# A change to a kernel

A Trainium2 kernel in raw Bass. Each change is traced through the code before it is run; then its result is given, and at the end why.

## The inputs

From the reference program:

~~~python
D_MODEL = 1024
BATCH = 1
SEQ = 128
DEPTH = 2
DEC_BATCH = 1
DEC_SEQ = 256
PAST_LEN = 128
GRID_W = 64
MOD_CHUNKS = 6
EPS = 1e-6
POOL_WIDTH = D_MODEL // 2
POOL_GROUPS = 4
POOL_GROUP_W = POOL_WIDTH // POOL_GROUPS
POOL_WINDOWS = (2, 4, 8, 16)
N_Q_HEADS = 8
N_KV_HEADS = 2
GQA_GROUP = N_Q_HEADS // N_KV_HEADS
HEAD_DIM = 64
ATTN_WIDTH = N_Q_HEADS * HEAD_DIM
KV_WIDTH = N_KV_HEADS * HEAD_DIM
WINDOW = 128
BLOCK = 128
ROPE_BASE = 10000.0
ATTN_SCALE = HEAD_DIM ** -0.5
SSD_HEADS = 16
SSD_HEADDIM = 64
SSD_INNER = SSD_HEADS * SSD_HEADDIM
SSD_GROUPS = 2
HEADS_PER_GROUP = SSD_HEADS // SSD_GROUPS
D_STATE = 128
CONV_W = 5
CHUNK = 128
CONV_CH = SSD_INNER + 2 * SSD_GROUPS * D_STATE
N_BRANCH = 3
D_FF = 4 * D_MODEL
IN_SIZES = (POOL_WIDTH, ATTN_WIDTH, KV_WIDTH, KV_WIDTH, SSD_INNER, CONV_CH, 2 * SSD_HEADS, N_BRANCH * D_MODEL)
IN_COLS = sum(IN_SIZES)
kernel_name = "hybrid_pool_swa_ssd_prefix_dit_step"
~~~

The reference program's inputs, by name, type and shape:

~~~text
x_prompt: float32 [1, 128, 1024]
x_sample: float32 [1, 256, 1024]
cache_k: float32 [1, 2, 128, 2, 64]
cache_v: float32 [1, 2, 128, 2, 64]
state_ssd: float32 [1, 2, 2, 16, 64, 128]
c: float32 [1, 1024]
c_ctx: float32 [1024]
w_mod: float32 [2, 1024, 6144]
b_mod: float32 [2, 6144]
norm1_g: float32 [2, 1024]
norm2_g: float32 [2, 1024]
w_in: float32 [2, 1024, 6944]
pool_w: float32 [2, 4, 128, 128]
pool_scale: float32 [2, 512]
w_pool_o: float32 [2, 512, 1024]
q_norm_g: float32 [2, 64]
k_norm_g: float32 [2, 64]
attn_sink: float32 [2, 8]
w_attn_o: float32 [2, 512, 1024]
conv_w: float32 [2, 5, 1536]
conv_b: float32 [2, 1536]
dt_bias: float32 [2, 2, 16]
a_log: float32 [2, 2, 16]
d_skip: float32 [2, 16]
ssd_norm_g: float32 [2, 1024]
w_ssd_o: float32 [2, 1024, 1024]
w_out: float32 [2, 1024, 1024]
w_mlp1: float32 [2, 1024, 4096]
w_mlp2: float32 [2, 4096, 1024]
~~~

## The kernel

This version passes the check below. Parts that the changes do not touch are left out, as marked.

~~~python
from contextlib import ExitStack
import numpy as np
import concourse.bass as bass
from concourse import mybir
F32 = mybir.dt.float32
F32R = mybir.dt.float32r
ALU = mybir.AluOpType
ACT = mybir.ActivationFunctionType
AX_X = mybir.AxisListType.X
P = 128
D = 1024
KT = D // P
DEPTH = 2
CTX = 128
LAT = 256
T = CTX + LAT
# ... lines 17 to 37 left out
CVW = CTX + 2 + LAT
PPW = 8 + CTX + 8 + LAT + 8
SEG = ((0, CTX), (CTX, T))
# ... lines 41 to 47 left out
    def run(l, name, n, first=0):
# ... lines 49 to 69 left out
ORDER = unit_order()
UNIT = {u: n for n, u in enumerate(ORDER)}
RAW = 8
WS = 4
STEP_ENDS, LOADS, SPLIT = [], [], []
# ... lines 75 to 81 left out
SPLIT_AT = {u: n for n, u in enumerate(SPLIT)}
def tile_banks():
    banks, used = {}, {0: None, 1: None, 2: None, 3: None}
    lru = [0, 1, 2, 3]
    def claim(tile, among=(0, 1, 2, 3)):
        b = next(x for x in lru if x in among)
        lru.remove(b)
        lru.append(b)
        banks[tile] = (b, used[b])
        used[b] = tile
# ... lines 92 to 117 left out
BANKS = tile_banks()
# ... lines 119 to 160 left out
def backbone_step(nc, consts, x_prompt, x_sample, cache_k, cache_v, state_ssd, c, c_ctx, w_mod, b_mod, norm1_g,
# ... lines 162 to 184 left out
    with ExitStack() as ctx:
        def sb(name, shape, dt=F32):
            return ctx.enter_context(nc.sbuf_tensor(name, shape, dt))
        def sb_two_types(name, name_r, shape):
            offset = (nc.sbuf_base + 31) // 32 * 32
            return sb(name, shape), nc.alloc_sbuf_tensor_at(name_r, shape, F32R, offset=offset)
        def sem(name):
            return ctx.enter_context(nc.semaphore(name))
        slots = [sb_two_types(f"raw{i}", f"wlo{i}", [P, 1024]) for i in range(RAW)]
        raw, wlo = [r[:] for r, _ in slots], [w[:] for _, w in slots]
# ... lines 195 to 204 stand in the diff
        blo += [lo[:] for _, lo in gate2_blo]
        arena_g = sb("arena_g", [P, 4 * T + KT * T])
        arena_s = sb("arena_s", [P, 7680])
        xbuf = sb("xbuf", [P, TT, INNER])
        bc_cm = sb("bc_cm", [P, 4, CVW])
        b_tm = sb("b_tm", [P, TT, 2 * P])
        cbs = sb("cbs", [P, TT, P])
        cst = sb("cst", [P, CONST_COLS])
        tri_r = sb("tri_r", [P, 2, P], F32R)
        mask_r = sb("mask_r", [P, 3, P], F32R)
        tb = sb("tb", [P, 4, 392])
        rows_a = sb("rows_a", [100, P])
        rows_b = sb("rows_b", [48, P])
        pcols = sb("pcol", [P, DEPTH, 148])
        pw = sb("pw", [P, 4, P])
        bcast = sb("bcast", [P, 216])
        kvc = sb("kvc", [P, 2, P])
        modcs = sb("modc", [P, DEPTH, 48, 2])
        coefs = sb("coef", [P, DEPTH, 2, KT, 2])
        csil = sb("csil", [P, 2, KT])
        c4 = sb("c4", [P, KT * 60])
        dts = sb("dts", [P, 14, TT * 2 * SH])
# ... lines 227 to 230 left out
        small = sb("small", [P, 112])
        bank = [ctx.enter_context(nc.psum_tensor(f"bank{i}", [P, 512], F32)) for i in range(4)]
        seg_ps = ctx.enter_context(nc.psum_tensor("seg_ps", [P, 2, 512], F32))
        y_ps = ctx.enter_context(nc.psum_tensor("y_ps", [P, 2, 512], F32))
        aux = y_ps[:, 1, :]
        ybank = y_ps[:, 0, :]
# ... lines 237 to 242 left out
        comb, eps = const("comb"), const("eps")
        tri = (upper, lower)
        qkT_at = (seg_ps[:, 0, :], seg_ps[:, 1, :], ybank, aux, seg_ps[:, 0, :])
        crow = arena_s[0:16, 0:P]
        modrow = arena_s[:, 4096 + 4 * PPW:4096 + 4 * PPW + 512]
        gate = [arena_g[:, k * T:(k + 1) * T] for k in range(4)]
        merged = arena_g[:, 4 * T:].rearrange("p (k t) -> p k t", k=KT)
# ... lines 250 to 252 left out
        ew = arena_s[:, 0:2048].rearrange("p (b h i) -> p b h i", b=2, h=HG)
        dtx = arena_s[:, 2048:3072].rearrange("p (d n) -> p d n", d=2)
        dtxd = arena_s[:, 3072:4096].rearrange("p (d n) -> p d n", d=2)
        st = arena_s[:, 4096:6144].rearrange("p (d n) -> p d n", d=4)
        stage = arena_s[:, 6144:7680].rearrange("p (d n) -> p d n", d=3)
        qT = arena_s[:, 0:1536].rearrange("p (h t) -> p h t", h=4)
        kT = arena_s[:, 1536:2560].rearrange("p (h t) -> p h t", h=2)
        prob = arena_s[:, 2560:3328].rearrange("p (h t) -> p h t", h=2)
        kdup = arena_s[:, 2560:3584].rearrange("p (n c) -> p n c", n=4)
        probT = arena_s[:, 3328:4096].rearrange("p (h t) -> p h t", h=2)
        pu = arena_s[:, 4096:4096 + 4 * PPW].rearrange("p (g t) -> p g t", g=4)
# ... lines 264 to 269 stand in the diff
            return (pcol[:, 0:60].rearrange("p (w j) -> p w j", w=CONV_W), pcol[:, 60:72], pcol[:, 72:80], pcol[:, 80:88],
                    pcol[:, 88:92], pcol[:, 92:100], pcol[:, 100:148])
        qg, kg, sink = bcast[:, 0:64], bcast[:, 64:128], bcast[:, 128:136]
        dtb, alog, dskip = bcast[:, 136:168], bcast[:, 168:200], bcast[:, 200:216]
        (dtr, dtv, dta, dte, dtw, dtl, dtm, dtd, dtf, adt, acs, eac, etot, wdec) = [dts[:, i] for i in range(14)]
        nsink, nmax, nbias, sadd, sexp = (small[:, 0:8], small[:, 8:10], small[:, 10:12], small[:, 12:14],
                                          small[:, 14:16])
# ... lines 277 to 282 stand in the diff
                                                               sem("column_loaded"))
        tri_ready, ctrans, csil_ready, c4_ready = (sem("tri_ready"), sem("ctrans"), sem("csil_ready"),
                                                              sem("c4_ready"))
# ... lines 286 to 288 left out
        modrow_ready, modcol_done, modc_ready = sem("modrow_ready"), sem("modcol_done"), sem("modc_ready")
        t_ready, h_hi, h_ready = sem("t_ready"), sem("h_hi"), sem("h_ready")
        x_wo, x_mlp = sem("x_wo"), sem("x_mlp")
# ... lines 292 to 310 left out
                                                            sem("ydiag_done"), sem("y_free"))
        state_loaded, state_staged, state_out = sem("state_loaded"), sem("state_staged"), sem("state_out")
        zs_ready, yz_ready, ysq_ready, yn_ready, ytrans, ssd_hi, ssd_ready = (sem("zs_ready"), sem("yz_ready"),
# ... lines 314 to 320 stand in the diff
        kv_out, out_staged, out_stored, ytm_done = sem("kv_out"), sem("out_staged"), sem("out_stored"), sem("ytm_done")
        dve_link, pool_link, kvd_ready, act_free = sem("dve_link"), sem("pool_link"), sem("kvd_ready"), sem("act_free")
        block = ctx.enter_context(nc.Block())
        def step_end(l, name, i, m=None):
            u = UNIT[l, name, i]
            return STEP_ENDS[u] if m is None else STEP_ENDS[u] - STEPS_OF.get(name, 2) + m + 1
        def split_end(l, name, i):
            u = UNIT[l, name, i]
            return min(len([v for v in SPLIT if v <= u]) - 1 + WS, len([v for v in SPLIT if v <= u + RAW - 2]))
        def freed(tile):
            l, name, i = tile
            if name == "kvd":
# ... lines 333 to 346 left out
                return pmix_ready, l * 4 + i + 1
            if name == "z":
                return zs_ready, l * 6 + i + 1
# ... lines 350 to 356 stand in the diff
        @block.sync
        def _(sp):
            sp.dma_start(cst[:], consts).then_inc(const_loaded, 16)
# ... lines 360 to 363 left out
            def issue(l, name, i, src, width):
                u = UNIT[l, name, i]
# ... lines 366 to 370 left out
            def wide(l, name, i, w, k0, c0):
                issue(l, name, i, w[k0:k0 + 256, c0:c0 + 512], 512)
            def tall(l, name, i, w, k0, c0):
                issue(l, name, i, w[k0:k0 + 512, c0:c0 + 256], 256)
            def mod(l, name, i):
                wide(l, name, i, w_mod_r, l * D + (i % 4) * 256, (i // 4 + (4 if name == "mod2" else 0)) * 512)
# ... lines 377 to 404 left out
            for l in range(DEPTH):
# ... lines 406 to 480 left out
                for j in range(64):
                    q, b, kh = j // 16, (j % 8) // 2, j % 2
# ... lines 483 to 488 left out
            sp.wait_ge(state_out, DEPTH * 64)
            sp.wait_ge(kv_out, DEPTH * 32)
# ... lines 491 to 495 left out
        def _(pe):
# ... lines 497 to 499 left out
            for k in range(KT):
                if k >= 4:
                    pe.wait_ge(x_mlp, k - 3)
                for t in range(TT):
                    last = nc.tensor.transpose(bank[k % 4][:, tm_cols(t)], xbuf[:, t, tm_cols(k)], ident)
                last.then_inc(xtrans, 1)
            pe.wait_ge(x_mlp, KT)
# ... lines 507 to 509 left out
            for l in range(DEPTH):
                def claim(tile):
                    b, before = BANKS[tile]
                    if before is not None:
                        signal, value = freed(before)
                        pe.wait_ge(signal, value)
                    return bank[b]
# ... lines 517 to 527 stand in the diff
                            ins = nc.tensor.matmul(dst, ul[:, k, tm_cols(m)], hi[k0 + k], start=False, stop=last and k == 3)
                        ins.then_inc(gemm_step, 1)
                def gemm_tm(name, i, cols):
                    kq = i % 4
                    uh, ul = (w.rearrange("p (k n) -> p k n", k=2)[:, :, 0:cols] for w in halves(UNIT[l, name, i]))
                    for t in range(TT):
                        tile = (l, name, 3 * (i // 4) + t)
                        dst = (claim(tile) if kq == 0 else bank[BANKS[tile][0]])[:, 0:cols]
                        for k in range(2):
                            a = 2 * kq + k
                            nc.tensor.matmul(dst, ahi[a][:, tm_cols(t)], uh[:, k, :], start=kq == 0 and k == 0, stop=False)
                            nc.tensor.matmul(dst, alo[a][:, tm_cols(t)], uh[:, k, :], start=False, stop=False)
                            ins = nc.tensor.matmul(dst, ahi[a][:, tm_cols(t)], ul[:, k, :], start=False, stop=kq == 3 and k == 1)
                        ins.then_inc(gemm_step, 1)
                def gemm_mod(of, name, i):
                    n, kq = i // 4, i % 4
                    u = UNIT[of, name, i]
# ... lines 545 to 547 left out
                    else:
                        dst = (claim((of, name, 0)) if i == 0 else bank[BANKS[of, name, 0][0]])[:]
# ... lines 550 to 567 left out
                def stats(of, norm, k_range):
                    for k in k_range:
                        pe.wait_ge(sq_ready, (of * 2 + norm) * KT + k + 1)
                        nc.tensor.matmul(ybank[:, 0:T], ones, tb[:, k % 2, 0:T], start=k == 0, stop=k == KT - 1)\
                            .then_inc(sq_used, 1)
# ... lines 573 to 585 left out
                for kq in range(4):
                    pe.wait_ge(h_ready, l * 2 * KT + 2 * kq + 2)
# ... lines 588 to 697 left out
                pe.wait_ge(modc_ready, l * 2 + 2)
# ... lines 699 to 803 left out
                for i in range(4):
                    gemm_cm("gsb", i, ahi, alo, 4 * (i % 2), i % 2 == 0, i % 2 == 1)
# ... lines 806 to 808 left out
                spare = (seg_ps[:, 0, :], seg_ps[:, 1, :], ybank, aux)
# ... lines 810 to 815 left out
                for b in range(4):
                    for kh in range(2):
                        if b == 0:
                            pe.wait_ge(ssd_ready, l * KT + 4 * kh + 4)
                        gemm_cm("so", 2 * b + kh, ahi, alo, 4 * kh, kh == 0, kh == 1)
                for b in range(4):
                    for kh in range(2):
                        if b == 0:
                            pe.wait_ge(m_ready, l * KT + 4 * kh + 4)
# ... lines 825 to 844 stand in the diff
                            gemm_cm("mlp", 16 * q + j, bhi, blo, 4 * kh, kh == 0, kh == 1)
                        if later and 16 * q + j in MOD_AT:
                            gemm_mod(l + 1, *later[MOD_AT[16 * q + j]])
                        if l + 1 < DEPTH and (q, j) == (0, 3):
                            row_transposes(l + 1)
                        if l + 1 < DEPTH and (q, j) == (1, 1):
                            mod_columns(l + 1, 0)
                        if l + 1 < DEPTH and q == 3 and j in (11, 13, 15):
                            stats(l + 1, 0, (j - 11, j - 10))
                if l + 1 < DEPTH:
                    stats(l + 1, 0, (6, 7))
            pe.wait_ge(x_mlp, (DEPTH * 4 + 1) * KT)
            for k in range(KT):
                if k >= 4:
                    pe.wait_ge(out_staged, k - 3)
                for t in range(TT):
                    ins = nc.tensor.transpose(bank[k % 4][:, tm_cols(t)], xT[:, k, tm_cols(t)], ident)
                ins.then_inc(ytm_done, 1)
        @block.scalar
        def _(act):
            act.wait_ge(const_loaded, 48)
            nc.scalar.copy(tri_r[:], cst[:, CONST["upper"][0]:CONST["lower"][1]].rearrange("p (s n) -> p s n", s=2))\
                .then_inc(tri_ready, 1)
            for n, name in enumerate(("ident", "mask1", "mask2")):
                nc.scalar.copy(mask_r[:, n, :], const(name)).then_inc(tri_ready, 1)
# ... lines 870 to 876 left out
            def weights_to(end):
                while split[0] < end:
                    n = split[0]
                    u = SPLIT[n]
                    act.wait_ge(raw_loaded[u % RAW], LOADS[u])
                    if n >= WS:
                        act.wait_ge(gemm_step, STEP_ENDS[SPLIT[n - WS]])
                    src, dst = raw[u % RAW], whi[:, n % WS, :]
                    if ORDER[u][1] == "kvd":
                        src, dst = (w.rearrange("p (k n) -> p k n", k=2)[:, :, 0:KVD_COLS] for w in (src, dst))
                    nc.scalar.copy(dst, src).then_inc(hi_ready, 1)
                    split[0] += 1
            for l in range(DEPTH):
                convw, convb, n1col, n2col, pscol, ssdcol, bmcol = columns(l)
                def ahead(name, i):
                    weights_to(split_end(l, name, i))
                def done(name, i, m=None, of=l):
                    act.wait_ge(gemm_step, step_end(of, name, i, m))
                def squares(of, norm, k):
                    if norm == 0:
                        act.wait_ge(x_mlp, of * 4 * KT + k + 1)
                    else:
                        act.wait_ge(x_wo, of * KT + k + 1)
# ... lines 900 to 912 stand in the diff
                    if of == 0 and part == 1:
                        act.wait_ge(pooled_ready, 4)
                    if of * 2 + part:
                        act.wait_ge(modcol_done, of * 2 + part)
                    src = seg_ps[:, part, :] if of else bank[BANKS[of, name, 0][0]][:]
                    nc.scalar.copy(modrow, src).then_inc(modrow_ready, 1)
# ... lines 919 to 939 stand in the diff
                for t in range(TT):
                    done("kvd", 3, t)
                    src = bank[BANKS[l, "kvd", t][0]]
                    nc.scalar.copy(qk[:, t, 512:640], src[:, 0:128])
                    nc.scalar.copy(val[:, t, :], src[:, 128:256]).then_inc(qkv_ready, 1)
                    nc.scalar.copy(dtr[:, t * 32:t * 32 + 32], src[:, 256:KVD_COLS]).then_inc(kvd_ready, 1)
                ahead("q", 3)
                for t in range(TT):
                    done("q", 3, t)
                    nc.scalar.copy(qk[:, t, 0:512], bank[BANKS[l, "q", t][0]][:]).then_inc(qkv_ready, 1)
                def conv_in(b):
                    ahead("xbc", 2 * b + 1)
                    for m in range(2):
                        j = 2 * b + m
                        done("xbc", 2 * b + 1, m)
                        if j >= 2:
                            act.wait_ge(conv_ready, l * 12 + j - 1)
                        src = bank[BANKS[l, "xbc", j][0]]
                        nc.scalar.copy(cpad[:, j % 2, 2:2 + CTX], src[:, 0:CTX])
                        nc.scalar.copy(cpad[:, j % 2, 4 + CTX:4 + T], src[:, CTX:T]).then_inc(cpad_ready, 1)
                def conv_out(b):
                    for j in (2 * b, 2 * b + 1):
                        act.wait_ge(conv_ready, l * 12 + j + 1)
                        dst = tb[:, 2 + j % 2, 0:CVW] if j < 8 else bc_cm[:, j - 8, :]
                        nc.scalar.activation(dst, tb[:, 2 + j % 2, 0:CVW], ACT.Silu).then_inc(silu_ready, 1)
                def x_copies(b):
                    for j in (2 * b, 2 * b + 1):
# ... lines 967 to 969 left out
                        nc.scalar.copy(dst, src).then_inc(xtm_ready, 1)
                act.wait_ge(pads_zeroed, (l + 1) * 6)
                for b in range(6):
# ... lines 973 to 976 left out
                    if b == 0:
                        act.wait_ge(qkss_ready, l + 1)
                        nc.scalar.activation(rsq, ssq, ACT.Sqrt, bias=eps, scale=1.0 / HD).then_inc(qkroot_ready, 1)
                for b in range(2):
                    ahead("pool", 2 * b + 1)
                    for m in range(2):
# ... lines 983 to 986 left out
                        nc.scalar.copy(pu[:, g, 16 + CTX:16 + T], src[:, CTX:T]).then_inc(pu_ready, 1)
                act.wait_ge(dt_step, l * 5 + 2)
                nc.scalar.activation(dte, dta, ACT.Exp, scale=-1.0).then_inc(dt_act, 1)
# ... lines 990 to 993 left out
                nc.scalar.copy(adt_hi[:], adt).then_inc(dt_act, 1)
# ... lines 995 to 1000 left out
                for t in range(TT):
                    act.wait_ge(qkT_done, l * 5 + t + 1)
                    nc.scalar.copy(qT[:, :, tm_cols(t)], qkT_at[t].rearrange("p (h t) -> p h t", h=4)).then_inc(qkT_ready, 1)
                for kv in range(2):
                    act.wait_ge(qkT_done, l * 5 + 4 + kv)
                    nc.scalar.copy(kT[:, kv, :], qkT_at[3 + kv]).then_inc(qkT_ready, 1)
# ... lines 1007 to 1017 left out
                def attn_round(i):
                    t, hp = i // 4, i % 4
                    act.wait_ge(pv_done, l * 12 + i + 1)
                    nc.scalar.copy(bhi[4 + hp][:, tm_cols(t)], ybank[:, 384:512]).then_inc(attn_hi, 1)
                def pool_round(g):
                    act.wait_ge(pmix_done, l * 4 + g + 1)
                    src = bank[BANKS[l, "pmix", g][0]]
                    nc.scalar.activation(bhi[g][:, :], src[:, 0:T], ACT.Copy, scale=pscol[:, g:g + 1]).then_inc(pmix_hi, 1)
# ... lines 1026 to 1053 left out
                for i in range(12):
# ... lines 1055 to 1057 left out
                    nc.scalar.copy(probT[:, :, 0:n * P], y_ps[:, :, 0:n * P]).then_inc(pT_ready, 1)
# ... lines 1059 to 1066 left out
                nc.scalar.copy(acs, aux[:, 0:96]).then_inc(acs_ready, 1)
# ... lines 1068 to 1077 left out
                def evac(g, n, dst, signal):
                    act.wait_ge(aux_done, (l * 2 + g) * 13 + n + 1)
                    nc.scalar.copy(dst, aux).then_inc(signal, 1)
# ... lines 1081 to 1108 left out
                for n in range(2):
                    ahead("z", 4 * n + 3)
                    for t in range(TT):
# ... lines 1112 to 1117 left out
                        nc.scalar.activation(dtx[:, i % 2, :], bank[BANKS[l, "z", i][0]][:], ACT.Silu).then_inc(zs_ready, 1)
                for t in range(TT):
# ... lines 1120 to 1122 left out
                    nc.scalar.activation(ew[:, t % 2].rearrange("p h i -> p (h i)"), xbuf[:, t, :], ACT.Square,
                                         accum_out=ysum[:, t:t + 1]).then_inc(ysq_ready, 1)
                ahead("gsb", 1)
                act.wait_ge(ysq_ready, (l + 1) * TT)
                nc.scalar.activation(yrs, ysum, ACT.Sqrt, bias=eps, scale=1.0 / INNER).then_inc(yroot_ready, 1)
                gate_rows("gsb", 1)
                ahead("gsb", 3)
                gate_rows("gsb", 3)
                for k in range(KT):
                    act.wait_ge(ytrans, l * KT + k + 1)
                    spare = (seg_ps[:, 0, :], seg_ps[:, 1, :], ybank, aux)[k % 4]
                    nc.scalar.activation(ahi[k][:, :], spare[:, 0:T], ACT.Copy, scale=ssdcol[:, k:k + 1]).then_inc(ssd_hi, 1)
                for b in range(4):
                    ahead("so", 2 * b + 1)
# ... lines 1137 to 1150 stand in the diff
                    for b in range(4):
                        ahead("mlp", 16 * q + 2 * b + 1)
# ... lines 1153 to 1165 stand in the diff
                        ahead("mlp", 16 * q + 8 + 2 * b + 1)
                        if l + 1 < DEPTH and q == 3:
                            squares(l + 1, 0, 2 * b)
                            squares(l + 1, 0, 2 * b + 1)
            for k in range(KT):
                act.wait_ge(ytm_done, k + 1)
                nc.scalar.copy(xbuf[:, :, tm_cols(k)], bank[k % 4][:, 0:T].rearrange("p (t n) -> p t n", t=TT))\
                    .then_inc(out_staged, 1)
        @block.vector
        def _(dve):
            nc.vector.memset(c4[:], 0.0).then_inc(c4_ready, 1)
            for k in range(KT):
                dve.wait_ge(xtrans, k + 1)
                nc.vector.tensor_copy(xT[:, k, :], bank[k % 4][:, 0:T]).then_inc(x_mlp, 1)
            split, linked = [0], [0]
            def link(ins):
                linked[0] += 1
                ins.then_inc(dve_link, 1)
                dve.wait_ge(dve_link, linked[0])
            def weights_to(end):
                while split[0] < end:
                    n = split[0]
                    u = SPLIT[n]
                    dve.wait_ge(hi_ready, n + 1)
                    full, top, rest = raw[u % RAW], whi[:, n % WS, :], wlo[u % RAW]
                    if ORDER[u][1] == "kvd":
                        full, top, rest = (w.rearrange("p (k n) -> p k n", k=2)[:, :, 0:KVD_COLS] for w in (full, top, rest))
                    nc.vector.tensor_tensor(rest, full, top.bitcast(F32), ALU.subtract).then_inc(lo_ready, 1)
                    split[0] += 1
            for l in range(DEPTH):
                convw, convb, n1col, n2col, pscol, ssdcol, bmcol = columns(l)
                modc, coef = modcs[:, l], coefs[:, l]
                def ahead(name, i):
# ... lines 1199 to 1226 stand in the diff
                    n, at = ((4, 384), (8, 416))[part]
                    dve.wait_ge(modcol_done, of * 2 + part + 1)
                    if part == 0:
                        dve.wait_ge(pcol_ready, of + 1)
                    nc.vector.tensor_tensor(modcs[:, of, a:b, :].rearrange("p (n j) v -> p n j v", j=4),
                                            aux[:, at:at + 8 * n].rearrange("p (j n v) -> p n j v", j=4, v=2),
                                            bm[:, a:b].rearrange("p (n j) -> p n j", j=4).unsqueeze(3)
                                            .to_broadcast([P, n, 4, 2]), ALU.add)\
                        .then_inc(modc_ready, 1)
                    dve.wait_ge(modc_ready, of * 2 + part + 1)
                    gain = (n1, n2)[part]
                    s = (8, 32)[part]
                    link(nc.vector.scalar_tensor_tensor(coefs[:, of, part], modcs[:, of, s:s + 8, :], 1.0,
# ... lines 1240 to 1246 stand in the diff
                for a, b in ((0, 2), (2 + CTX, 4 + CTX), (4 + T, 6 + T)):
                    nc.vector.memset(cpad[:, :, a:b], 0.0).then_inc(pads_zeroed, 1)
                for a, b in ((0, 8), (8 + CTX, 16 + CTX), (16 + T, 24 + T)):
                    nc.vector.memset(pu[:, :, a:b], 0.0).then_inc(pads_zeroed, 1)
                dve.wait_ge(param_loaded, (l + 1) * 9 * 16)
                link(nc.vector.tensor_scalar(nsink, sink, -1.0, None, ALU.mult))
                if l:
                    modulation(l, 1)
                ahead("kvd", 3)
                ahead("q", 3)
                def conv(b):
                    ahead("xbc", 2 * b + 1)
                    for j in (2 * b, 2 * b + 1):
# ... lines 1260 to 1264 left out
                        row, src = tb[:, 2 + j % 2, 0:CVW], cpad[:, j % 2, :]
                        link(nc.vector.tensor_scalar(row, src[:, 0:CVW], convw[:, 0, j:j + 1], convb[:, j:j + 1], ALU.mult, ALU.add))
                        for w in range(1, CONV_W):
                            ins = nc.vector.scalar_tensor_tensor(row, src[:, w:w + CVW], convw[:, w, j:j + 1], row, ALU.mult, ALU.add)
# ... lines 1269 to 1271 left out
                def qk_norm():
                    dve.wait_ge(qksq_ready, l + 1)
                    heads = [P, TT, NQK, HD]
                    nc.vector.tensor_reduce(ssq, rtmp.rearrange("p t (h d) -> p t h d", d=HD), AX_X, ALU.add).then_inc(qkss_ready, 1)
# ... lines 1276 to 1281 left out
                    for t in range(TT):
                        nc.vector.tensor_tensor(qkh[:, t, 0:8], qkh[:, t, 0:8], qg.unsqueeze(1).to_broadcast([P, 8, HD]), ALU.mult)
                        ins = nc.vector.tensor_tensor(qkh[:, t, 8:10], qkh[:, t, 8:10], kg.unsqueeze(1).to_broadcast([P, 2, HD]),
# ... lines 1285 to 1287 left out
                def qk_rope():
                    qkh = qk.rearrange("p t (h d) -> p t h d", d=HD)
                    rt = rtmp.rearrange("p t (h d) -> p t h d", d=HD)
                    for t in (1, 2):
                        link(nc.vector.tensor_tensor(rt[:, 0], qkh[:, t], rope[:, t - 1, 0:1, :].to_broadcast([P, NQK, HD]), ALU.mult))
                        dve.wait_ge(qkrot_half, l * 4 + 2 * t)
                        ins = nc.vector.tensor_tensor(qkh[:, t], rt[:, 0], rt[:, t], ALU.add)
# ... lines 1295 to 1297 left out
                def softplus():
                    by_t = lambda v: v.rearrange("p (t h) -> p t h", t=TT)
                    wide = lambda v: v.unsqueeze(1).to_broadcast([P, TT, 2 * SH])
                    nc.vector.tensor_tensor(by_t(dtv), by_t(dtr), wide(dtb), ALU.add).then_inc(dt_step, 1)
                    dve.wait_ge(dt_step, l * 5 + 1)
                    nc.vector.scalar_tensor_tensor(dta, dtv, -1.0, dtv, ALU.mult, ALU.max).then_inc(dt_step, 1)
                    dve.wait_ge(dt_act, l * 4 + 1)
                    nc.vector.tensor_scalar(dtw, dte, 1.0, None, ALU.add).then_inc(dt_step, 1)
# ... lines 1306 to 1313 left out
                    nc.vector.scalar_tensor_tensor(dta, dtv, 0.0, dtl, ALU.max, ALU.add).then_inc(dt_step, 1)
# ... lines 1315 to 1320 left out
                    nc.vector.tensor_scalar(nadt_lo[:], adt_lo[:].bitcast(F32), -1.0, None, ALU.mult).then_inc(adt_ready, 1)
# ... lines 1322 to 1330 left out
                def head_max(i):
# ... lines 1332 to 1338 left out
                    nc.vector.tensor_tensor(sadd, nbias, sink[:, 2 * hp:2 * hp + 2], ALU.add).then_inc(sadd_ready, 1)
# ... lines 1340 to 1347 left out
                def attn_rest(i):
                    t, hp = i // 4, i % 4
                    dve.wait_ge(attn_hi, l * 12 + i + 1)
                    nc.vector.tensor_tensor(blo[4 + hp][:, tm_cols(t)], ybank[:, 384:512], bhi[4 + hp][:, tm_cols(t)].bitcast(F32),
                                            ALU.subtract).then_inc(attn_ready, 1)
                def pooled(g):
                    dve.wait_ge(pwin_ready, l * 4 + g + 1)
                    a, b = 8, 16 + T
                    nc.vector.scalar_tensor_tensor(pu[:, g, a:b], pwin[:, g % 2, a:b], 1.0 / WINDOWS[g], pu[:, g, a:b],
                                                   ALU.mult, ALU.subtract).then_inc(pooled_ready, 1)
                def pool_rest(g):
                    dve.wait_ge(pmix_hi, l * 4 + g + 1)
                    nc.vector.scalar_tensor_tensor(blo[g][:, :], bank[BANKS[l, "pmix", g][0]][:, 0:T], pscol[:, g:g + 1],
                                                   bhi[g][:, :].bitcast(F32), ALU.mult, ALU.subtract).then_inc(pmix_ready, 1)
# ... lines 1362 to 1400 left out
                nc.vector.tensor_tensor(dtm, aux[:, 96:192], acs, ALU.subtract).then_inc(rem_ready, 1)
                dve.wait_ge(decay_ready, l + 1)
                nc.vector.tensor_tensor(wdec, wdec, dta, ALU.mult).then_inc(wdec_ready, 1)
                def weigh(g, i):
                    t, e = i // 2, i % 2
                    dve.wait_ge(exp_ready, (l * 2 + g) * 6 + i + 1)
                    nc.vector.scalar_tensor_tensor(ew[:, e], ew[:, e], 1.0, cbs[:, t, :].unsqueeze(1).to_broadcast([P, HG, P]),
                                                   ALU.min, ALU.mult).then_inc(w_ready, 1)
# ... lines 1409 to 1413 left out
                def next_state(g, n, t, e, src, dst):
# ... lines 1415 to 1417 left out
                    nc.vector.tensor_tensor(st[:, dst, :], st[:, dst, :], aux, ALU.add).then_inc(aux_free, 1)
                def y_diag(g, t):
                    cols = slice(g * 512, g * 512 + 512)
                    dve.wait_ge(xd_ready, (l * 2 + g) * 3 + t + 1)
                    dve.wait_ge(ydiag_done, (l * 2 + g) * 6 + 2 * t + 2)
                    nc.vector.tensor_tensor(xbuf[:, t, cols], xbuf[:, t, cols], ybank, ALU.add).then_inc(y_free, 1)
                    dve.wait_ge(y_free, (l * 2 + g) * 3 + t + 1)
                def y_off(g, n, t, e):
                    cols = slice(g * 512, g * 512 + 512)
                    dve.wait_ge(aux_done, (l * 2 + g) * 13 + n + 1)
                    nc.vector.tensor_tensor(heads(ytmp), heads(aux), per_head(eac, t, e, g), ALU.mult).then_inc(aux_free, 1)
                    dve.wait_ge(aux_free, (l * 2 + g) * 13 + n + 1)
                    link(nc.vector.tensor_tensor(xbuf[:, t, cols], xbuf[:, t, cols], ytmp, ALU.add))
                for g in range(2):
# ... lines 1432 to 1434 left out
                    nc.vector.tensor_copy(cbs[:].rearrange("p t n -> p (t n)"), aux[:, 0:T]).then_inc(aux_free, 1)
# ... lines 1436 to 1464 left out
                for n in range(2):
                    ahead("z", 4 * n + 3)
                    for t in range(TT):
                        cols = slice(n * 512, n * 512 + 512)
# ... lines 1469 to 1474 left out
                for t in range(TT):
                    nc.vector.tensor_scalar(xbuf[:, t, :], xbuf[:, t, :], yrs[:, t:t + 1], None, ALU.mult).then_inc(yn_ready, 1)
                ahead("gsb", 3)
                for k in range(KT):
                    dve.wait_ge(ssd_hi, l * KT + k + 1)
                    spare = (seg_ps[:, 0, :], seg_ps[:, 1, :], ybank, aux)[k % 4]
                    nc.vector.scalar_tensor_tensor(alo[k][:, :], spare[:, 0:T], ssdcol[:, k:k + 1], ahi[k][:, :].bitcast(F32),
                                                   ALU.mult, ALU.subtract).then_inc(ssd_ready, 1)
                for b in range(4):
                    ahead("so", 2 * b + 1)
                    for m in range(2):
                        k = 2 * b + m
                        done("so", 2 * b + 1, m)
                        gated(k, 16 + k, (l, "so", k), mtmp, (gate if k < 4 else gate2)[k % 4])
                        dve.wait_ge(gated_ready, l * 24 + 16 + k + 1)
                        nc.vector.tensor_tensor(merged[:, k, :], merged[:, k, :], mtmp, ALU.add).then_inc(merged_full, 1)
                        dve.wait_ge(m_hi, l * KT + k + 1)
                        nc.vector.scalar_tensor_tensor(blo[k][:, :], merged[:, k, :], 0.5, bhi[k][:, :].bitcast(F32), ALU.mult,
                                                       ALU.subtract).then_inc(m_ready, 1)
                def add_to_x(k, gain, psum, signal):
                    for v, (a, b) in enumerate(SEG):
                        ins = nc.vector.scalar_tensor_tensor(xT[:, k, a:b], psum[:, a:b], modc[:, gain + k, v:v + 1], xT[:, k, a:b],
                                                             ALU.mult, ALU.add)
                    ins.then_inc(signal, 1)
                for b in range(4):
                    ahead("wo", 2 * b + 1)
                    for m in range(2):
# ... lines 1502 to 1522 stand in the diff
                            k = 2 * b + m
                            done("mlp", 16 * q + 8 + 2 * b + 1, m)
                            add_to_x(k, 40, bank[BANKS[l, "mlp", 16 * q + 8 + k][0]], x_mlp)
        @block.gpsimd
        def _(pool):
            pool_links = [0]
            def link(ins):
                pool_links[0] += 1
                ins.then_inc(pool_link, 1)
                pool.wait_ge(pool_link, pool_links[0])
            for l in range(DEPTH):
                pool.wait_ge(qkv_ready, (l + 1) * 6)
                nc.gpsimd.tensor_tensor(rtmp, qk, qk, ALU.mult).then_inc(qksq_ready, 1)
# ... lines 1536 to 1545 left out
                for g in range(4):
# ... lines 1547 to 1551 left out
                    lo, hi, shift = 1, PPW, 1
                    for level in range(1, g + 1):
                        lo, hi = lo + shift, hi - shift
# ... lines 1555 to 1558 left out
                    for a, b in ((8, 8 + CTX), (16 + CTX, 16 + T)):
                        ends = s[:, a:b].rearrange("p (e i) -> p e i", i=8)[:, ::(b - a) // 8 - 1, :]
                        ins = nc.gpsimd.tensor_tensor(ends, ends, edge[:, g], ALU.mult)
# ... lines 1562 to 1613 left out
~~~

## The check

Each version is built for the chip and then run in the instruction-level simulator with its race detector on. The run must end, and the outputs must be finite and agree with the reference within bounds. A version can fail by a data race, a semaphore race, a deadlock, NaN or inf, wrong values, a read of memory that it has not written, or a refusal by the build. The simulator fills memory that was never written with NaN and refuses most reads of bytes that still belong to an earlier tile.

## Change 1, to the kernel above

~~~diff
--- before.py
+++ after.py
@@ -195,10 +195,11 @@
         whi = sb("whi", [P, WS, 1024], F32R)
         xT = sb("xT", [P, KT, T])
         def rows_of(name):
-            t = sb(name, [P, KT, T], F32R)
-            return [t[:, k, :] for k in range(KT)]
-        ahi, alo = rows_of("ahi"), rows_of("alo")
-        bhi = rows_of("bhi")
+            t = sb(name, [P, KT, T + 2], F32R)
+            return t, [t[:, k, 0:T] for k in range(KT)]
+        (ahi_all, ahi), (alo_all, alo) = rows_of("ahi"), rows_of("alo")
+        bhi_all = sb("bhi", [P, KT, T], F32R)
+        bhi = [bhi_all[:, k, :] for k in range(KT)]
         blo = [sb(f"blo{k}", [P, T], F32R)[:] for k in range(4)]
         gate2_blo = [sb_two_types(f"gate2_{k}", f"blo{k}", [P, T]) for k in range(4, 8)]
         gate2 = [g[:] for g, _ in gate2_blo]
@@ -264,6 +265,7 @@
         pwin = arena_s[:, 4096 + 4 * PPW:4096 + 6 * PPW].rearrange("p (g t) -> p g t", g=2)
         cpad = arena_s[:, 6544:6544 + 2 * CPW].rearrange("p (j t) -> p j t", j=2)
         mtmp = tb[:, 2, 0:T]
+        rstd2 = arena_s[:, 0:T]
         ytmp = tb[:].rearrange("p a b -> p (a b)")[:, 0:512]
         def columns(l):
             pcol = pcols[:, l, :]
@@ -277,6 +279,7 @@
         den, rden, ysum, yrs = small[:, 16:18], small[:, 18:20], small[:, 20:23], small[:, 24:27]
         ssq = small[:, 32:62]
         rsq = small[:, 64:94]
+        hbias = small[:, 96:100].rearrange("p (n v) -> p n v", v=2)
         raw_loaded = [sem(f"raw_loaded{i}") for i in range(RAW)]
         hi_ready, lo_ready, gemm_step = sem("hi_ready"), sem("lo_ready"), sem("gemm_step")
         const_loaded, x_loaded, param_loaded, column_loaded = (sem("const_loaded"), sem("x_loaded"), sem("param_loaded"),
@@ -314,7 +317,8 @@
                           sem("ysq_ready"), sem("yn_ready"), sem("ytrans"), sem("ssd_hi"), sem("ssd_ready"))
         gate_ready, gated_ready, merged_step, merged_full, m_hi, m_ready = (sem("gate_ready"), sem("gated_ready"),
                           sem("merged_step"), sem("merged_full"), sem("m_hi"), sem("m_ready"))
-        relu_ready, hid_hi, hid_ready = sem("relu_ready"), sem("hid_hi"), sem("hid_ready")
+        scaled_ready, relu_ready, hid_hi, hid_ready = sem("scaled_ready"), sem("relu_ready"), sem("hid_hi"), sem("hid_ready")
+        shift_hi = sem("shift_hi")
         root_ready, qkss_ready, qkroot_ready, yroot_ready = (sem("root_ready"), sem("qkss_ready"), sem("qkroot_ready"),
                                                              sem("yroot_ready"))
         hid_sq, kdup_ready, pwin_ready = sem("hid_sq"), sem("kdup_ready"), sem("pwin_ready")
@@ -350,7 +354,7 @@
             if name == "wo":
                 return x_wo, l * KT + i + 1
             q, k = i // 16, i % 16
-            return (relu_ready, (l * 4 + q) * KT + k + 1) if k < 8 else (x_mlp, (l * 4 + q) * KT + k + 1)
+            return (scaled_ready, (l * 4 + q) * KT + k + 1) if k < 8 else (x_mlp, (l * 4 + q) * KT + k + 1)
         def tm_cols(i):
             return slice(i * P, (i + 1) * P)
         CV = ((0, P), (CTX + 2, CTX + 2 + P), (CTX + 2 + P, CVW))
@@ -517,11 +521,11 @@
                 def halves(u):
                     pe.wait_ge(lo_ready, SPLIT_AT[u] + 1)
                     return whi[:, SPLIT_AT[u] % WS, :], wlo[u % RAW]
-                def gemm_cm(name, i, hi, lo, k0, first, last):
+                def gemm_cm(name, i, hi, lo, k0, first, last, cols=T):
                     uh, ul = (w.rearrange("p (k n) -> p k n", k=4) for w in halves(UNIT[l, name, i]))
                     for m in range(2):
                         tile = (l, name, 2 * i + m if first and last else i - i % 2 + m)
-                        dst = (claim(tile) if first else bank[BANKS[tile][0]])[:, 0:T]
+                        dst = (claim(tile) if first else bank[BANKS[tile][0]])[:, 0:cols]
                         for k in range(4):
                             nc.tensor.matmul(dst, uh[:, k, tm_cols(m)], hi[k0 + k], start=first and k == 0, stop=False)
                             nc.tensor.matmul(dst, uh[:, k, tm_cols(m)], lo[k0 + k], start=False, stop=False)
@@ -825,20 +829,22 @@
                         gemm_cm("wo", 2 * b + kh, bhi, blo, 4 * kh, kh == 0, kh == 1)
                     if b >= 1:
                         stats(l, 1, (2 * b - 2, 2 * b - 1))
-                stats(l, 1, (6, 7))
                 later = []
                 if l + 1 < DEPTH:
                     later = [("mod1", i) for i in range(16)] + [("mod2", i) for i in range(32 - MOD_LATE)]
                     for name, i in later[0:MOD_LATE]:
                         gemm_mod(l + 1, name, i)
                     later = later[MOD_LATE:]
+                hx, lx = ([t[:, k, :] for k in range(KT)] for t in (ahi_all, alo_all))
                 for q in range(4):
                     for j in range(16):
                         kh = j % 2
                         if j < 8:
                             if j < 2 and q == 0:
                                 pe.wait_ge(h_ready, l * 2 * KT + KT + 4 * kh + 4)
-                            gemm_cm("mlp", 16 * q + j, ahi, alo, 4 * kh, kh == 0, kh == 1)
+                            gemm_cm("mlp", 16 * q + j, hx, lx, 4 * kh, kh == 0, kh == 1, T + 2)
+                            if j == 0 and q == 0:
+                                stats(l, 1, (6, 7))
                         else:
                             if j < 10:
                                 pe.wait_ge(hid_ready, (l * 4 + q) * KT + 4 * kh + 4)
@@ -900,13 +906,17 @@
                     if k >= 2:
                         act.wait_ge(sq_used, (of * 2 + norm) * KT + k - 1)
                     nc.scalar.activation(tb[:, k % 2, 0:T], xT[:, k, :], ACT.Square).then_inc(sq_ready, 1)
-                def h_rows(norm, k_range):
+                def h_rows(k_range):
                     for k in k_range:
-                        act.wait_ge(t_ready, (l * 2 + norm) * KT + k + 1)
+                        act.wait_ge(t_ready, l * KT + k + 1)
                         for v, (a, b) in enumerate(SEG):
                             ins = nc.scalar.activation(ahi[k][:, a:b], tb[:, 2 + k % 2, a:b], ACT.Identity,
-                                                       bias=modcs[:, l, 24 * norm + k, v:v + 1], scale=coefs[:, l, norm, k, v:v + 1])
+                                                       bias=modcs[:, l, k, v:v + 1], scale=coefs[:, l, 0, k, v:v + 1])
                         ins.then_inc(h_hi, 1)
+                def scaled_hi(k):
+                    for v, (a, b) in enumerate(SEG):
+                        ins = nc.scalar.activation(ahi[k][:, a:b], xT[:, k, a:b], ACT.Copy, scale=coefs[:, l, 1, k, v:v + 1])
+                    ins.then_inc(h_hi, 1)
                 def mod_rows(of, part):
                     name = ("mod1", "mod2")[part]
                     done(name, (15, 31)[part], of=of)
@@ -919,21 +929,21 @@
                 def column_copy(of):
                     act.wait_ge(ptrans, of + 1)
                     nc.scalar.copy(pcols[:, of, :], aux[:, 0:148]).then_inc(pcol_ready, 1)
-                def root(norm):
+                def root(norm, dst):
                     act.wait_ge(sq_used, (l * 2 + norm + 1) * KT)
-                    nc.scalar.activation(tb[:, 0, 0:T], ybank[:, 0:T], ACT.Sqrt, bias=eps, scale=1.0 / D).then_inc(root_ready, 1)
+                    nc.scalar.activation(dst, ybank[:, 0:T], ACT.Sqrt, bias=eps, scale=1.0 / D).then_inc(root_ready, 1)
                 if l == 0:
                     squares(0, 0, 0)
                     squares(0, 0, 1)
                     column_copy(0)
                     for k in range(2, KT):
                         squares(0, 0, k)
-                root(0)
+                root(0, tb[:, 0, 0:T])
                 if l == 0:
                     mod_rows(0, 0)
                 for kq in range(4):
                     weights_to(SPLIT_AT[UNIT[l, "kvd", kq]] + 1)
-                    h_rows(0, (2 * kq, 2 * kq + 1))
+                    h_rows((2 * kq, 2 * kq + 1))
                 if l:
                     mod_rows(l, 1)
                 ahead("kvd", 3)
@@ -1137,14 +1147,14 @@
                     for m in range(2):
                         act.wait_ge(merged_full, l * KT + 2 * b + m + 1)
                         nc.scalar.activation(bhi[2 * b + m][:, :], merged[:, 2 * b + m, :], ACT.Copy, scale=0.5).then_inc(m_hi, 1)
+                nc.scalar.copy(ahi_all[:, :, T:T + 2], modcs[:, l, 24:32, :]).then_inc(shift_hi, 1)
                 for b in range(4):
                     ahead("wo", 2 * b + 1)
                     for m in range(2):
                         squares(l, 1, 2 * b + m)
-                root(1)
-                for j in range(4):
-                    h_rows(1, (2 * j, 2 * j + 1))
-                    weights_to(SPLIT_AT[UNIT[l, "mlp", j]] + 1)
+                        scaled_hi(2 * b + m)
+                ahead("mlp", 0)
+                root(1, rstd2)
                 for q in range(4):
                     if l + 1 < DEPTH and q == 1:
                         mod_rows(l + 1, 0)
@@ -1153,13 +1163,15 @@
                         for m in range(2):
                             k = 2 * b + m
                             n = (l * 4 + q) * KT + k
-                            done("mlp", 16 * q + 2 * b + 1, m)
+                            act.wait_ge(scaled_ready, n + 1)
                             if n >= 2:
-                                act.wait_ge(hid_ready, n - 1)
-                            nc.scalar.activation(tb[:, k % 2, 0:T], bank[BANKS[l, "mlp", 16 * q + k][0]][:, 0:T], ACT.Relu)\
-                                .then_inc(relu_ready, 1)
+                                act.wait_ge(hid_sq, n - 1)
+                            row = tb[:, 2 + k % 2, 0:T]
+                            for v, (c, d) in enumerate(SEG):
+                                ins = nc.scalar.activation(row[:, c:d], tb[:, k % 2, c:d], ACT.Relu, bias=hbias[:, k % 2, v:v + 1])
+                            ins.then_inc(relu_ready, 1)
                             act.wait_ge(relu_ready, n + 1)
-                            nc.scalar.activation(bhi[k][:, :], tb[:, k % 2, 0:T], ACT.Square).then_inc(hid_hi, 1)
+                            nc.scalar.activation(bhi[k][:, :], row, ACT.Square).then_inc(hid_hi, 1)
                         if l + 1 < DEPTH and q == 0 and b == 2:
                             column_copy(l + 1)
                     for b in range(4):
@@ -1199,28 +1211,34 @@
                     weights_to(split_end(l, name, i))
                 def done(name, i, m=None):
                     dve.wait_ge(gemm_step, step_end(l, name, i, m))
-                def norm_rows(norm, name):
+                def norm_rows():
                     rstd = tb[:, 0, 0:T]
-                    dve.wait_ge(root_ready, l * 2 + norm + 1)
+                    dve.wait_ge(root_ready, l * 2 + 1)
                     link(nc.vector.reciprocal(rstd, rstd))
                     def scaled(k):
                         nc.vector.tensor_tensor(tb[:, 2 + k % 2, 0:T], xT[:, k, :], rstd, ALU.mult).then_inc(t_ready, 1)
                     scaled(0)
                     scaled(1)
                     for k in range(KT):
-                        dve.wait_ge(h_hi, (l * 2 + norm) * KT + k + 1)
+                        dve.wait_ge(h_hi, l * 2 * KT + k + 1)
                         row = tb[:, 2 + k % 2, :]
                         for v, (a, b) in enumerate(SEG):
-                            ins = nc.vector.tensor_scalar(row[:, a:b], row[:, a:b], coef[:, norm, k, v:v + 1],
-                                                          modc[:, 24 * norm + k, v:v + 1], ALU.mult, ALU.add)
+                            ins = nc.vector.tensor_scalar(row[:, a:b], row[:, a:b], coef[:, 0, k, v:v + 1], modc[:, k, v:v + 1],
+                                                          ALU.mult, ALU.add)
                         link(ins)
                         nc.vector.tensor_tensor(alo[k][:, :], row[:, 0:T], ahi[k][:, :].bitcast(F32), ALU.subtract)\
                             .then_inc(h_ready, 1)
                         if k + 2 < KT:
-                            dve.wait_ge(h_ready, (l * 2 + norm) * KT + k + 1)
+                            dve.wait_ge(h_ready, l * 2 * KT + k + 1)
                             scaled(k + 2)
                         if k % 2:
-                            weights_to(SPLIT_AT[UNIT[l, name, k // 2]] + 1)
+                            weights_to(SPLIT_AT[UNIT[l, "kvd", k // 2]] + 1)
+                def scaled_lo(k):
+                    dve.wait_ge(h_hi, (l * 2 + 1) * KT + k + 1)
+                    for v, (a, b) in enumerate(SEG):
+                        ins = nc.vector.scalar_tensor_tensor(alo[k][:, a:b], xT[:, k, a:b], coef[:, 1, k, v:v + 1],
+                                                             ahi[k][:, a:b].bitcast(F32), ALU.mult, ALU.subtract)
+                    ins.then_inc(h_ready, 1)
                 def modulation(of, part):
                     n1, n2, bm = columns(of)[2], columns(of)[3], columns(of)[6]
                     a, b = ((0, 16), (16, 48))[part]
@@ -1240,7 +1258,7 @@
                                                         gain.unsqueeze(2).to_broadcast([P, KT, 2]), ALU.add, ALU.mult))
                 if l == 0:
                     modulation(0, 0)
-                norm_rows(0, "kvd")
+                norm_rows()
                 if l:
                     dve.wait_ge(ssd_ready, l * KT)
                     dve.wait_ge(state_out, l * 64)
@@ -1502,21 +1520,36 @@
                         k = 2 * b + m
                         done("wo", 2 * b + 1, m)
                         add_to_x(k, 16, bank[BANKS[l, "wo", k][0]], x_wo)
-                norm_rows(1, "mlp")
+                    if b == 0:
+                        dve.wait_ge(shift_hi, l + 1)
+                        nc.vector.tensor_tensor(alo_all[:, :, T:T + 2], modc[:, 24:32, :], ahi_all[:, :, T:T + 2].bitcast(F32),
+                                                ALU.subtract)
+                    dve.wait_ge(x_wo, l * KT + 2 * b + 2)
+                    scaled_lo(2 * b)
+                    scaled_lo(2 * b + 1)
+                ahead("mlp", 0)
+                dve.wait_ge(root_ready, l * 2 + 2)
+                link(nc.vector.reciprocal(rstd2, rstd2))
                 for q in range(4):
                     for b in range(4):
                         ahead("mlp", 16 * q + 2 * b + 1)
+                        n = (l * 4 + q) * KT + 2 * b
+                        for m in range(2):
+                            psum = bank[BANKS[l, "mlp", 16 * q + 2 * b + m][0]]
+                            done("mlp", 16 * q + 2 * b + 1, m)
+                            if n:
+                                dve.wait_ge(hid_ready, n + m - 1)
+                            nc.vector.tensor_copy(hbias[:, m, :], psum[:, T:T + 2])
+                            nc.vector.tensor_tensor(tb[:, m, 0:T], psum[:, 0:T], rstd2, ALU.mult).then_inc(scaled_ready, 1)
                         for m in range(2):
                             k = 2 * b + m
-                            n = (l * 4 + q) * KT + k
-                            row = tb[:, 2 + k % 2, 0:T]
-                            dve.wait_ge(relu_ready, n + 1)
-                            nc.vector.tensor_tensor(row, tb[:, k % 2, 0:T], tb[:, k % 2, 0:T], ALU.mult).then_inc(hid_sq, 1)
-                            dve.wait_ge(hid_sq, n + 1)
-                            dve.wait_ge(hid_hi, n + 1)
-                            nc.vector.tensor_tensor(blo[k][:, :], row, bhi[k][:, :].bitcast(F32), ALU.subtract).then_inc(hid_ready, 1)
-                        if l + 1 < DEPTH and q == 1 and b == 1:
-                            modulation(l + 1, 0)
+                            row = tb[:, 2 + m, 0:T]
+                            dve.wait_ge(relu_ready, n + m + 1)
+                            nc.vector.tensor_tensor(tb[:, m, 0:T], row, row, ALU.mult).then_inc(hid_sq, 1)
+                            dve.wait_ge(hid_sq, n + m + 1)
+                            dve.wait_ge(hid_hi, n + m + 1)
+                            nc.vector.tensor_tensor(blo[k][:, :], tb[:, m, 0:T], bhi[k][:, :].bitcast(F32), ALU.subtract)\
+                                .then_inc(hid_ready, 1)
                     for b in range(4):
                         ahead("mlp", 16 * q + 8 + 2 * b + 1)
                         for m in range(2):
~~~

### Trace

1. The diff, in order.
- `ahi`, `alo` grow to `[P, KT, T + 2]`; `bhi` keeps T columns.
- New views: `rstd2 = arena_s[:, 0:T]`, `hbias = small[:, 96:100]`.
- New semaphores: `scaled_ready`, `shift_hi`. The first-half "mlp" tiles are now freed by `scaled_ready`.
- `gemm_cm` gains `cols`. The up-projection uses T + 2 = 386 columns, and `stats(l, 1, (6, 7))` moves behind mlp unit 0.
- ScalarE: `h_rows` serves norm 0 only; `scaled_hi`, the shift copy and `root(1, rstd2)` are new; Relu takes `bias=hbias`.
- VectorE: `norm_rows` serves norm 0 only; `scaled_lo`, the shift remainder, `hbias` and the scaling by `rstd2` are new. The mlp loop is rewritten, and its block with `modulation(l + 1, 0)` disappears.

2. Shapes. 386 fp32 columns are 1544 bytes, inside a 2048-byte bank. Added SBUF is 2 × 8 × 2 × 4 = 128 bytes per partition. `hbias` ends at column 100 of `small`'s 112, and `rsq` ends at 94. These close.

3. Are columns T:T+2 written before the mlp matmuls? ScalarE copies `modcs[:, l, 24:32, :]` into `ahi_all` and increments `shift_hi`. VectorE waits for `l + 1`, then writes the `alo_all` columns ahead of `scaled_lo(0)`. PE waits for `h_ready` at `l*16 + 8 + 4*kh + 4`, which for l = 0 is 12 and 16. VectorE's queue is strict FIFO and those increments sit on later instructions. The columns are in place before PE reads them.

4. Could the wo section deadlock? Trip b = 0: VectorE adds k = 0, 1, raising `x_wo` to 2; ScalarE squares and scales both; `scaled_lo` needs `h_hi` 9 and 10. Trip b = 1: `squares(2)` needs `sq_used` 8 + 1, supplied by PE's `stats(0, 1)` after the b = 1 gemm. That gemm needs weights already split by both engines. Trip b = 3: `squares(6)` needs `sq_used` 8 + 5, from `stats(4, 5)` after the b = 3 gemm. No cycle appears.

5. `stats(6, 7)` now follows mlp unit 0. Before `root(1, rstd2)`, ScalarE calls `ahead("mlp", 0)`, and VectorE does the same before waiting for `root_ready`. `split_end` asks at most for split index idx + 3, whose `whi` slot needs the step of idx − 1, a unit before mlp 0. PE can therefore run unit 0, then the stats, and `sq_used` reaches 16. This closes.

6. The hidden rows. For l = 0, q = 0, b = 0: VectorE writes `hbias[:, 0]` and `tb[:, 0]`, raising `scaled_ready` to 1; ScalarE writes `tb[:, 2]` (`relu_ready` 1), then `bhi[0]` (`hid_hi` 1); VectorE squares into `tb[:, 0]` (`hid_sq` 1) and writes `blo[0]` (`hid_ready` 1). The m = 1 row repeats this. At b = 1, n = 2, the wait `hid_ready >= 1` precedes reuse of `tb[:, 0]`, and ScalarE has `hid_sq >= 1` before reusing `tb[:, 2]`. The last row, n = 63, needs `hid_ready` and `hid_sq` 62. `hbias[:, 0]` was read before `relu_ready` 1, which VectorE awaited. The rows are ordered.

7. Is `bhi[k]` overwritten while PE reads the previous quarter's hidden rows? ScalarE's `done` is gone, but `scaled_ready` follows VectorE's own `done` for the new unit. PE matmuls complete in program order, so the earlier reads have ended. The arithmetic holds too: columns 384, 385 carry W times the shift for the two segments, and Relu(rstd·psum + hbias) equals the old value.

8. The removed block held more than the hidden row:
`if l + 1 < DEPTH and q == 1 and b == 1:` / `modulation(l + 1, 0)`.
Who now writes `modcs[:, 1, 0:16, :]` and `coefs[:, 1, 0]`? Printed VectorE calls are `if l == 0: modulation(0, 0)` and `if l: modulation(l, 1)`. At l = 1 the second writes chunks 16:48 and `coefs[:, 1, 1]` only. The hunk offsets (+18 at 1240, +18 at 1502) leave no unshown replacement between. A call already among the left-out lines would have run twice in the passing version and spoiled its `modc_ready` count. So part 0 of layer 1 is never computed.

9. What meets that first? At l = 1 `norm_rows()` runs before `modulation(1, 1)`. VectorE waits for `root_ready` 3, takes the reciprocal, and `scaled(0)` raises `t_ready` to 9. ScalarE's `h_rows` waits for exactly `l * KT + k + 1` = 9, then runs with `bias=modcs[:, 1, 0, v:v + 1]` and `scale=coefs[:, 1, 0, 0, v:v + 1]`. Neither was ever written; both have the simulator's NaN fill. No `modc_ready` wait stands before this read. VectorE would read the same bytes after `h_hi` 17.

10. Would a hang come earlier? `modc_ready` ends layer 0 at 2. `modulation(1, 1)` would raise it to 3 and then wait for `of * 2 + part + 1` = 4 forever, and PE also waits for `modc_ready` 4. Both lie behind the layer-1 norm rows: `modulation(1, 1)` is after `norm_rows()` on VectorE's queue, and PE's printed wait follows the kvd gemms. The unwritten read comes first.

11. Weighing: the new mlp path closes, and layer 0 should finish. The lost `modulation(1, 0)` is certain on every schedule. The first effect is expected to be ScalarE's layer-1 `h_rows` reading never-written coefficients, which would surface either as the unwritten read or as the NaN it carries; the `modc_ready` hang stands later. The forecast is the read of unwritten memory.

Verdict before the run: it reads memory that it has not written, or goes out of bounds (chance of passing: 3 in 100).

### Result

The version read memory that it had not written, or went out of bounds.

~~~text
RuntimeError: Attempt to read data for sbuf tensor modc (id: 55) accessed memory that's uninitialized
~~~

## Trying a fix

Steps 8 and 9 found it: `modc` in the message is the tensor behind `modcs`, which layer 1's norm rows read with part 0 unwritten. The repair must supply the deleted `modulation(l + 1, 0)`, in its old place after `mod_columns(l + 1, 0)` has been requested on PE.

~~~diff
--- before.py
+++ after.py
@@ -1551,4 +1551,6 @@
                             nc.vector.tensor_tensor(blo[k][:, :], tb[:, m, 0:T], bhi[k][:, :].bitcast(F32), ALU.subtract)\
                                 .then_inc(hid_ready, 1)
+                        if l + 1 < DEPTH and q == 1 and b == 1:
+                            modulation(l + 1, 0)
                     for b in range(4):
                         ahead("mlp", 16 * q + 8 + 2 * b + 1)
~~~

The call fills `modcs[:, 1, 0:16, :]` and `coefs[:, 1, 0]` before layer 1 and raises `modc_ready` to 3, so `modulation(1, 1)` reaches 4. Its waits, `modcol_done` 3 and `pcol_ready` 2, are served by PE after unit 17 and by ScalarE's `column_copy` in quarter 0; neither needs a later VectorE row. No space is added. The remaining risk is a second fault in the new rows of layer 1, which the first run never reached; the printed waits appear to cover them. Chance of passing: 90 in 100.

The patched version passed the check.

The run confirms that the restored call cures the fault: layer 1's part 0 is written again, and no second fault appears in layer 1's new rows; the patched version was not run on a chip. The call stands in its old place, behind a block that the change rewrote, so no overlap and no part of the change is given up. The printed lines show no other lost call.

## Why change 1 failed

The rule that decides the case is in the message: the simulator refuses most reads of SBUF bytes that were never written, this one among them. The message names no instruction, so ScalarE's first `h_rows` activation of layer 1 is the likely reader rather than a shown one.

Before the change the dropped call, in layer 0's second quarter, wrote the values ahead of layer 1's scaled rows on VectorE's queue, and `t_ready` held ScalarE back until those rows.

A chip would be harmed (not run): layer 1 would use leftover values. By the code, `modulation(1, 1)` would then raise `modc_ready` only from 2 to 3 and wait for 4 for ever.

The trace in hindsight. The forecast was right. Step 8 decided it by listing the `modulation` calls left after the removed block, and step 9 followed the lack to ScalarE's `bias` operand; both hold. The result leaves step 9's exact instruction likely rather than shown. It shows nothing of step 10's later hang, which the patched version lacks, because the restored call brings `modc_ready` to 3 before layer 1's part 1 makes it 4. Step 8 met left-out lines, and bridged them by the equal offsets of +18 and by the semaphore count. Step 3 did not ask who orders the source of the shift copy. PE's `pe.wait_ge(modc_ready, l * 2 + 2)` precedes the so gemms, on which the `merged_full` that ScalarE awaits depends.

To carry over. When a loop body is rewritten, list every call the removed lines made for another layer or phase, and check for each buffer part it filled that a writer remains before the next layer's first read.
